# A change to a kernel

A Trainium2 kernel in raw Bass. Each change is traced through the code before it is run; then its result is given, and at the end why.

## The inputs

From the reference program:

~~~python
D_MODEL = 1024
BATCH = 1
SEQ = 512
DEPTH = 1
DEC_BATCH = 8
DEC_SEQ = 8
PAST_LEN = 1024
PAGE_SIZE = 128
GLA_HEADS = 4
GLA_DK = 64
GLA_DV = 128
GLA_GATE_RANK = 16
GLA_TAU = 16.0
GLA_CHUNK = 64
NSA_HEADS = 8
NSA_KV_HEADS = 2
NSA_GROUP = NSA_HEADS // NSA_KV_HEADS
NSA_HD = 64
CMP_LEN = 32
CMP_STRIDE = 16
SEL_BLOCK = 64
N_SEL = 8
WINDOW = 512
NSA_QBLOCK = 128
N_EXPERTS = 32
TOP_K = 4
D_EXPERT = 1024
SWIGLU_LIMIT = 7.0
SWIGLU_ALPHA = 1.702
MOE_BLOCK = 128
RMS_EPS = 1e-6
NEG_INF = -1e30
FORCE_SCORE = 1e4
GLA_QK_WIDTH = GLA_HEADS * GLA_DK
GLA_WIDTH = GLA_HEADS * GLA_DV
NSA_WIDTH = NSA_HEADS * NSA_HD
NSA_KV_WIDTH = 2 * NSA_KV_HEADS * NSA_HD
IN_SPLITS = (GLA_QK_WIDTH, GLA_QK_WIDTH, GLA_WIDTH, GLA_WIDTH, GLA_GATE_RANK,
             NSA_WIDTH, NSA_KV_WIDTH, NSA_KV_WIDTH, NSA_KV_WIDTH, 3 * NSA_HEADS)
D_IN = sum(IN_SPLITS)
MIX_WIDTH = GLA_WIDTH + NSA_WIDTH
kernel_name = "hymba_gla_nsa_moe_adaln_step"
~~~

The reference program's inputs, by name, type and shape:

~~~text
x_prompt: float32 [1, 512, 1024]
x_sample: float32 [8, 8, 1024]
c_prompt: float32 [1, 1024]
c_sample: float32 [8, 1024]
cache_cmp: float32 [1, 80, 128, 2, 2, 64]
cache_sel: float32 [1, 80, 128, 2, 2, 64]
state_win: float32 [1, 8, 512, 2, 2, 64]
state_gla: float32 [1, 8, 4, 64, 128]
page_table: int32 [8, 8]
w_ada: float32 [1, 1024, 6144]
b_ada: float32 [1, 6144]
g_mix: float32 [1, 1024]
g_ffn: float32 [1, 1024]
w_in: float32 [1, 1024, 2856]
w_a2: float32 [1, 16, 256]
b_a: float32 [1, 256]
g_gla: float32 [1, 128]
phi_pe: float32 [1, 2, 32, 64]
phi_w: float32 [1, 2, 2048, 64]
w_out: float32 [1, 1024, 1024]
w_router: float32 [1, 1024, 32]
b_router: float32 [1, 32]
w_gate: float32 [1, 32, 1024, 1024]
b_gate: float32 [1, 32, 1024]
w_up: float32 [1, 32, 1024, 1024]
b_up: float32 [1, 32, 1024]
w_down: float32 [1, 32, 1024, 1024]
b_down: float32 [1, 32, 1024]
g_final: float32 [1024]
~~~

## The kernel

This version passes the check below. Parts that the changes do not touch are left out, as marked.

~~~python
from contextlib import ExitStack
import numpy as np
import concourse.bass as bass
from concourse import mybir
F32 = mybir.dt.float32
F32R = mybir.dt.float32r
BF16 = mybir.dt.bfloat16
I32 = mybir.dt.int32
U32 = mybir.dt.uint32
ALU = mybir.AluOpType
ACT = mybir.ActivationFunctionType
AX = mybir.AxisListType
P = 128
D = 1024
KT = D // P
SEQ = 512
NSEQ, TS = 8, 8
NTOK = SEQ + NSEQ * TS
TILES = [(t * P, P) for t in range(SEQ // P)] + [(SEQ, NSEQ * TS)]
NT = len(TILES)
ST = NT - 1
PAST, PAGE = 1024, 128
GH, DK, DV, GRANK, CHUNK = 4, 64, 128, 16, 64
KVH, GRP, HD = 2, 4, 64
NE, TOPK, DE = 32, 4, 1024
# ... lines 26 to 30 left out
ARENA = 53200
# ... lines 32 to 41 left out
NCMP_P = SEQ // GAPS - 1
NCMP_S = PAST // GAPS - 1
# ... lines 44 to 46 left out
    cols, parts, at = {}, [], 0
# ... lines 48 to 81 left out
CONST_COLS, CONST_ARRAY, N_CONST_A, N_CONST_B = constants()
class Core:
    def __init__(self, nc, ctx, io):
        self.nc, self.ctx, self.io = nc, ctx, io
        self.arena_at = (nc.sbuf_base + 31) // 32 * 32
        self.arena = ctx.enter_context(nc.sbuf_tensor("arena", [P, ARENA], F32))
        self.psum = ctx.enter_context(nc.psum_tensor("banks", [P, 8, 512], F32))
        self.top = 0
        self.sems, self.carried = [], []
    def sem(self, name, carry=False):
        s = self.nc.alloc_semaphore(name=name)
        (self.carried if carry else self.sems).append(s)
        return s
# ... lines 95 to 98 left out
    def named(self, name, at, words):
        return self.nc.alloc_sbuf_tensor_at(name, [P, words], F32, offset=self.arena_at + 4 * at)
    def take(self, words):
        at = self.top
        self.top += (words + 7) // 8 * 8
        return self.arena[:, at:at + words]
    def const(self, name):
        at, n = CONST_COLS[name]
        return self.consts[:, at:at + n]
class Stack:
    def __init__(self, core, at, end, tensor=None):
        self.tensor, self.at, self.end = core.arena if tensor is None else tensor, at, end
    def take(self, words):
        at = self.at
        self.at += (words + 7) // 8 * 8
        assert self.at <= self.end, (self.at, self.end)
        return self.tensor[:, at:at + words]
def linker(engine, sem, count=None):
    count = [0] if count is None else count
    def link(ins):
        count[0] += 1
        ins.then_inc(sem, 1)
        engine.wait_ge(sem, count[0])
    return link
# ... lines 123 to 125 left out
def project(core):
    nc, io, ps = core.nc, core.io, core.psum
    mod, proj, x, consts = core.mod, core.proj, core.x, core.consts
    ident = core.const("ident")
    own = Stack(core, core.z0, ARENA)
    CH = KT * CW
# ... lines 132 to 145 left out
    gT, stat = own.take(KT), own.take(2 * NT)
    pr = core.proj_flat
    c9, cexp, junk = pr[0:9, 0:D], pr[0:9, D:2 * D], pr[:, 2 * D:3 * D]
# ... lines 149 to 164 left out
    C_PS, ADA, XT = 0, 1, 4
    s_const, s_c, s_x, s_b, s_g = (core.sem(n) for n in ("const_in", "c_in", "x_in", "b_ada_in", "g_mix_in"))
# ... lines 167 to 172 left out
    s_one, s_rstd, s_xn, s_xT, s_xTa, s_xTd = (core.sem(n) for n in ("sumsq_filled", "rstd_ready", "x_normed", "normedT_ps", "normedT_by_act", "normedT_by_dve"))
# ... lines 174 to 178 left out
    s_dve, s_act = core.sem("dve_p1"), core.sem("act_p1")
    core.s_const = s_const
    core.mod_d = nc.dram_tensor("modulation", [9, 6 * D], F32).ap()
    core.s_modout = core.sem("mod_out", carry=True)
# ... lines 183 to 448 left out
QN, KSF, KWF, GQF, GKF, GAF, NF = 0, 4, 5, 6, 8, 10, 11
def gla(core):
    nc, io, ps = core.nc, core.io, core.psum
    proj, feat, mix = core.proj, core.feat, core.mix
    ident = core.const("ident")
    own = Stack(core, core.z0, core.z1 - 2 * DV - NSEQ * 2 * DV)
    CH = SEQ // CHUNK
# ... lines 456 to 473 left out
    s_out = core.s_state_out = core.sem("state_out", carry=True)
# ... lines 475 to 479 left out
    s_atp, s_att, s_u, s_s, s_o = (core.sem(n) for n in ("att_ps", "att_ready", "upd_ps", "state_ready", "o_ps"))
    s_kb, s_ub, s_dec, s_sb = (core.sem(n) for n in ("kb_ready", "updb_ps", "stateb_decayed", "stateb_ready"))
    s_osb, s_sq, s_ssq, s_er, s_gate = (core.sem(n) for n in ("o_copied", "o_squared", "o_sumsq", "r_sigmoid", "gate_ready"))
    s_dve, s_act = core.sem("dve_p2"), core.sem("act_p2")
    core.s_kvout = core.sem("kv_stored", carry=True)
    core.n_kvout = 0
# ... lines 486 to 490 left out
        bank, i, _ = KEYS[t]
# ... lines 492 to 552 left out
        def _(pool):
            pool.memset(att, 0.0).then_inc(s_zero, 1)
            pool.memset(qdb, 0.0).then_inc(s_zero, 1)
            pool.wait_ge(s_zero, 2)
            pool.memset(proj[64:P, ST, C_GV:C_GV + 512], 0.0).then_inc(s_zero, 1)
            pool.wait_ge(core.s_pageno, 16)
            pool.wait_ge(s_zero, 3)
            pool.memset(r4, 1.0).then_inc(s_zero, 1)
            for i, page in page_numbers(core, pool, 1, range(SLOTS // 2)):
                load_page(core, pool, 1, i, page)
# ... lines 563 to 851 left out
NTILE = NSEQ * PAST // (2 * PAGE)
SUBS = PAST // GAPS
def page_buffers(core):
    own = Stack(core, 0, core.z_consts)
    core.phi = own.take(2 * GAPS * P).rearrange("p (c l n) -> p c l n", c=2, l=GAPS)
    early = own.take(SLOTS // 2 * 512).rearrange("p (u n) -> p u n", u=SLOTS // 2)
    core.pages = [early[:, i, :] for i in range(SLOTS // 2)]
    core.pe_in = own.take(P)
    core.page_no = own.take(64).bitcast(I32)
    core.r4 = own.take(2 * GH * NT).rearrange("p (a t h) -> p a t h", a=2, t=NT)
    core.s_phi, core.s_pageno = (core.sem(n, carry=True) for n in ("phi_in", "page_numbers_in"))
    core.s_page = [[core.sem(f"page_in{i}_{u}", carry=True) for u in range(2)] for i in range(SLOTS)]
# ... lines 864 to 870 left out
def compress(core):
    nc, io, ps = core.nc, core.io, core.psum
    proj, ident = core.proj, core.const("ident")
    own = Stack(core, core.z0, core.z1)
    NB = NCMP_S
    core.kc = own.take((NSEQ + 1) * NB).rearrange("p (s n) -> p s n", n=NB)
    core.vc = own.take((NSEQ + 1) * P).rearrange("p (s n) -> p s n", n=P)
    kc, vc = core.kc, core.vc
    core.z_att = own.at
    phi, pe_in = core.phi, core.pe_in
    late = own.take(SLOTS // 2 * 512).rearrange("p (u n) -> p u n", u=SLOTS // 2)
    core.pages = pages = core.pages + [late[:, i, :] for i in range(SLOTS // 2)]
    HALF = NSEQ // 2
# ... lines 884 to 896 left out
    s_acc, s_part, s_whole, s_kc, s_vt = (core.sem(n) for n in ("sums_ps", "other_half_moved", "halves_added", "kc_ready", "vT_ready"))
# ... lines 898 to 901 left out
        src = ps[:, n % 4, :]
# ... lines 903 to 913 left out
        seqs, nb = (1, NCMP_P) if i == NSEQ else (HALF, NCMP_S)
# ... lines 915 to 917 left out
    s_norm, s_sq, s_ssq, s_ln, s_rs = (core.sem(n) for n in ("gla_normed", "gla_squared", "gla_sumsq", "gla_log", "gla_rstd"))
    r4, mix = core.r4, core.mix
    sq = own.take(2 * 512).rearrange("p (t d) -> p t d", t=2)
    with nc.Block() as block:
        @block.sync
        def _(sp):
            for i0 in range(SLOTS // 2, NTILE, 4):
                for i, page in page_numbers(core, sp, 0, range(i0, i0 + 4)):
                    if i >= SLOTS:
                        sp.wait_ge(s_tr, number[("tile", i - SLOTS)] + 1)
                    load_page(core, sp, 0, i, page)
            sp.wait_ge(core.s_kvout, core.n_kvout)
            sp.wait_ge(core.s_state_out, 32)
        @block.gpsimd
        def _(pool):
            for i0 in range(SLOTS // 2, NTILE, 4):
                for i, page in page_numbers(core, pool, 1, range(i0, i0 + 4)):
                    if i >= SLOTS:
                        pool.wait_ge(s_tr, number[("tile", i - SLOTS)] + 1)
                    load_page(core, pool, 1, i, page)
# ... lines 938 to 984 left out
        def _(act):
# ... lines 986 to 996 left out
            def finish(half):
                for c, dst in enumerate((kc, vT)):
                    act.wait_ge(s_whole, 4 * half + 2 * c + 2)
                    if half == 0 and c == 0:
                        act.wait_ge(s_whole, 4)
                    pe_bias = whole[:, 0, c, SUB_PE:SUB_PE + 1]
                    out = dst[:, HALF * half:HALF * (half + 1), 0:NCMP_S]
                    blocks = whole[:, half, c, 0:HALF * SUBS].rearrange("p (s n) -> p s n", n=SUBS)[:, :, 0:NCMP_S]
                    act.activation(out, blocks, ACT.Identity, bias=pe_bias).then_inc(s_vt if c else s_kc, 1)
                    if half == 0:
                        act.activation(dst[:, NSEQ, 0:NCMP_P], whole[:, 0, c, SUB_P:SUB_P + NCMP_P], ACT.Identity,
                                       bias=pe_bias).then_inc(s_vt if c else s_kc, 1)
# ... lines 1009 to 1026 left out
        def _(dve):
            def add_halves(half):
                n = subs(half)
                for g in range(4):
                    c, h = divmod(g, 2)
                    dve.wait_ge(s_part, 4 * half + g + 1)
                    rows = slice(64 * h, 64 * h + 64)
                    dve.tensor_tensor(whole[rows, half, c, 0:n - 1], ps[rows, 4 + g, h:n - 1 + h],
                                      part[rows, c, 1 - h:n - h], ALU.add).then_inc(s_whole, 1)
            def finish_mix(t):
                n = TILES[t][1]
                o = mix[0:n, t, 0:512]
                o4 = o.rearrange("p (h v) -> p h v", h=GH)
                dve.tensor_tensor(o4, o4, bcast(r4[0:n, 1, t, :], 2, DV), ALU.mult).then_inc(s_norm, 1)
                dve.wait_ge(s_norm, t + 1)
                dve.tensor_tensor(o, o, mix[0:n, t, 512:1024], ALU.mult)
            for n in range(1, FIRST, 2):
                evacuate(dve, n, dve.tensor_copy).then_inc(s_trd, 1)
                if n == 3:
                    o = mix[:, ST - 2:ST, 0:512]
                    dve.tensor_tensor(sq, o, o, ALU.mult).then_inc(s_sq, 1)
                if n == 5:
                    dve.wait_ge(s_sq, 1)
                    dve.reduce_sum(r4[:, 0, ST - 2:ST, :], sq.rearrange("p t (h v) -> p t h v", h=GH), AX.X).then_inc(s_ssq, 1)
                if n >= 9:
                    if n == 9:
                        dve.wait_ge(s_rs, 1)
                    finish_mix(n // 2 - 4)
            add_halves(0)
            for n in range(FIRST + 1 - FIRST % 2, LAST, 2):
                evacuate(dve, n, dve.tensor_copy).then_inc(s_trd, 1)
            add_halves(1)
            if LAST % 2 == 1:
                evacuate(dve, LAST, dve.tensor_copy).then_inc(s_trd, 1)
# ... lines 1061 to 1063 left out
    core.z_past = core.z1 - 4 * PAST // PAGE * 256 - 64
    top = Stack(core, core.z_past, core.z1)
    core.table = top.take(64).bitcast(I32)
    core.sel = top.take(4 * PAST // PAGE * 256).rearrange("p (u k n) -> p u k n", u=4, k=PAST // PAGE)
    core.win = core.proj[:, 0:ST, 0:SEQ // P * 256].rearrange("p u (k n) -> p u k n", k=SEQ // P)
    core.s_table = core.sem("table2_in", carry=True)
    more = core.feat.rearrange("p i n -> p (i n)")[:, GQF * NTOK:GQF * NTOK + 2 * SEQ // P * 256]
    core.more_win = more.rearrange("p (u k n) -> p u k n", u=2, k=SEQ // P)
    core.s_sel = [core.sem(f"sel_in{i}", carry=True) for i in range(HELD)]
    core.s_win = [core.sem(f"old_win_in{i}", carry=True) for i in range(HELD)]
# ... lines 1074 to 1091 left out
def prompt_attention(core):
    nc, io, ps = core.nc, core.io, core.psum
    proj, feat, mix, ident, kc, vc = core.proj, core.feat, core.mix, core.const("ident"), core.kc, core.vc
    past_buffers(core)
    own = Stack(core, core.z_att, core.z_past)
    core.gates = own.take(NT * 24).rearrange("p (t n) -> p t n", t=NT)
    core.identb = own.take(P // 2).bitcast(BF16)
    core.maskb = own.take((P + 256 + 8 + 8 * NCMP_P) // 2).bitcast(BF16)
    core.z_samp = own.at
    gates, identb, maskb = core.gates, core.identb, core.maskb
# ... lines 1102 to 1113 left out
    SC = HD ** -0.5
# ... lines 1115 to 1121 left out
    s_o, s_oc, s_back, s_ou = (core.sem(n) for n in ("poT_ps", "poT_copied", "po_ps", "po_used"))
    s_dve = core.sem("dve_p4")
# ... lines 1124 to 1138 left out
    with nc.Block() as block:
        @block.gpsimd
        def _(pool):
            for h in range(KVH):
                rows = slice(64 * (1 - h), 64 * (1 - h) + 64)
                pool.memset(kzc[rows, h * NCMP_P:(h + 1) * NCMP_P], 0.0).then_inc(s_zero, 1)
            pool.wait_ge(core.s_table, 16)
            for b in range(1, HELD, 2):
                load_past(core, pool, b, past_numbers(core, pool, b))
        @block.sync
        def _(sp):
            sp.dma_start(core.table[0:1, 0:NSEQ * PAST // PAGE],
                         core.io["page_table"].rearrange("b n -> (b n)").unsqueeze(0)).then_inc(core.s_table, 16)
            sp.wait_ge(core.s_table, 16)
            for b in range(0, HELD, 2):
                load_past(core, sp, b, past_numbers(core, sp, b))
        @block.scalar
        def _(act):
            def copy(o, s):
                return act.activation(o, s, ACT.Copy)
            act.activation(gates[:, 0:ST, :], proj[:, 0:ST, C_NG:C_NG + 24], ACT.Exp, scale=-1.0)
            act.activation(gates[0:64, ST, :], proj[0:64, ST, C_NG:C_NG + 24], ACT.Exp, scale=-1.0).then_inc(s_ge, 1)
            def exp_cmp(u):
                act.wait_ge(s_mc, u + 1)
                for h in range(KVH):
                    last = act.activation(pc[:, u % 2, h, :], ps[:, BACK, CMP + h * NCMP_P:CMP + (h + 1) * NCMP_P], ACT.Exp,
                                          scale=SC, bias=mx[:, u % 2, h:h + 1], accum_out=su[:, u % 2, h:h + 1])
                last.then_inc(s_pc, 1)
            def exps(u, b):
                nk = keys_of(u)
                act.wait_ge(s_m[b], u + 1)
                for h in range(KVH):
                    i = 2 + 2 * b + h
                    last = act.activation(pp[:, u % 2, b, h, 0:nk], ps[:, 2 * b + h, 0:nk], ACT.Exp, scale=SC,
                                          bias=mx[:, u % 2, i:i + 1], accum_out=su[:, u % 2, i:i + 1])
                last.then_inc(s_p[b], 1)
            def copy_out(u):
                act.wait_ge(s_o, u + 1)
                copy(oT, ps[:, OUT, 0:3 * P].rearrange("p (b n) -> p b n", b=3)).then_inc(s_oc, 1)
            exp_cmp(0)
            exps(0, 0)
            exps(0, 1)
            for u in range(NU):
                if u >= 1:
                    copy_out(u - 1)
                for r in (2, 4):
                    move(act, u, r, copy).then_inc(s_pta, 1)
                if u + 1 < NU:
                    exp_cmp(u + 1)
                    exps(u + 1, 0)
                    exps(u + 1, 1)
            copy_out(NU - 1)
        @block.vector
        def _(dve):
# ... lines 1193 to 1198 left out
            at = 0
# ... lines 1200 to 1234 left out
            def finish(u):
                t, g = divmod(u, GRP)
                dve.wait_ge(s_back, u + 1)
                o = ps[:, BACK, 0:6 * HD].rearrange("p (b n) -> p b n", b=6)
                dve.tensor_tensor(tmp, o, bcast(co[:, u % 2, :], 2, HD), ALU.mult).then_inc(s_ou, 1)
                dve.wait_ge(s_ou, u + 1)
                dst = mix[:, t, 512:1024].rearrange("p (h g d) -> p g h d", h=KVH, g=GRP)[:, g]
                link(dve.tensor_tensor(dst, tmp[:, 0:2, :], tmp[:, 2:4, :], ALU.add))
                link(dve.tensor_tensor(dst, dst, tmp[:, 4:6, :], ALU.add))
# ... lines 1244 to 1263 left out
        def _(pe):
# ... lines 1265 to 1307 left out
            def values(u):
                if u >= 1:
                    pe.wait_ge(s_oc, u)
                nb = u // GRP + 1
# ... lines 1312 to 1350 left out
def sample_attention(core):
    nc, io, ps = core.nc, core.io, core.psum
    proj, feat, mix, ident, kc, vc = core.proj, core.feat, core.mix, core.const("ident"), core.kc, core.vc
    gates, identb, maskb = core.gates, core.identb, core.maskb
    own = Stack(core, core.z_samp, core.z1 - 4 * PAST // PAGE * 256 - 64)
# ... lines 1356 to 1360 left out
    NU, SC = NSEQ // 2, HD ** -0.5
# ... lines 1362 to 1375 left out
    core.nsa_d = nsa_d = nc.dram_tensor("nsa_rows", [KVH, GRP, NSEQ, TS, HD], F32).ap()
# ... lines 1377 to 1393 left out
    core.s_rout = s_rout = [core.sem(f"res_out{u}", carry=True) for u in range(2)]
    s_dve = core.sem("dve_p5")
    def evacuate(eng, n, copy):
        kind, i, r = rounds[n]
        src = ps[:, T0 + n % 3, :]
        eng.wait_ge(s_tr, n + 1)
        if kind == "p":
            rows = 64 if r == 2 else P
            nb = 3 if r == 2 else 4
# ... lines 1403 to 1409 left out
    with nc.Block() as block:
        @block.sync
        def _(sp):
            sp.dma_start(gate_d, gates[0:R, ST, :]).then_inc(s_gd, 16)
            sp.wait_ge(s_gd, 16)
            for b in range(NSEQ):
                sp.dma_start(grow[64 * (b % 2):64 * (b % 2) + 64, b // 2, :],
                             gate_d[TS * b:TS * b + TS, :].rearrange("t (q b) -> q t b", b=3)).then_inc(s_gr, 16)
            for b in range(HELD, NSEQ, 2):
                pages = past_numbers(core, sp, b)
                sp.wait_ge(s_pv, (b - HELD) // 2 + 1)
                load_past(core, sp, b, pages)
            for i in range(NU):
                sp.wait_ge(s_res, i + 1)
                for s in range(2):
                    for h in range(KVH):
                        sp.dma_start(nsa_d[h, :, 2 * i + s, :, :],
                                     res[64 * s + 32 * h:64 * s + 32 * h + 32, i % 2, h * HD:(h + 1) * HD]
                                     ).then_inc(s_rout[i % 2], 16)
        @block.gpsimd
        def _(pool):
            pool.memset(qs, 0.0).then_inc(s_zero, 1)
            pool.memset(pc, 0.0).then_inc(s_zero, 1)
            for i in range(NU):
                b = 2 * i + HELD + 1
                if b < NSEQ:
                    pages = past_numbers(core, pool, b)
                    pool.wait_ge(s_pv, i + 1)
                    load_past(core, pool, b, pages)
        @block.scalar
        def _(act):
# ... lines 1441 to 1462 left out
            for i in range(NU):
                last = act.activation(pc[:, i, 0:NCMP_S], ps[:, O, CMP + i * NCMP_S:CMP + (i + 1) * NCMP_S], ACT.Exp, scale=SC,
                                      bias=mxc[:, i:i + 1], accum_out=suc[:, i:i + 1])
# ... lines 1466 to 1560 left out
        def _(pe):
# ... lines 1562 to 1570 left out
            def keys(i):
                for r in range(6):
# ... lines 1573 to 1580 left out
                    for k in range(4):
                        src = past_page(core, b, 4 * q + k)[:, 0:P] if q < 2 else past_window(core, b)[:, k, 0:P]
# ... lines 1583 to 1613 left out
            def values(i):
# ... lines 1615 to 1617 left out
                def group(br, terms):
# ... lines 1619 to 1657 left out
def routing_tables(core):
    words = 3 * 512
    own = Stack(core, 0, words, core.named("routing", core.z_consts - words, words))
    core.xg = own.take(D)
    core.row_of, core.weight_of = own.take(NSLOT).bitcast(I32), own.take(NSLOT)
    core.tokens, core.none = own.take(1).bitcast(I32), own.take(1).bitcast(I32)
    core.blocks = own.take(NSLOT + 5).bitcast(I32)
    core.eye, core.unit = own.take(P), own.take(1)
    core.s_xg = core.sem("rows_gathered", carry=True)
def write_table(core, dve, link, k0, k1, bank):
    src = core.psum[:, bank, 0:2 * (k1 - k0)].rearrange("p (w k) -> p w k", w=2)
# ... lines 1669 to 1684 left out
    pool.indirect_dma_start(core.xg, None, core.h2_d, bass.IndirectOffsetOnAxis(ap=core.tokens.bitcast(U32), axis=0),
                            bounds_check=NTOK - 1, oob_is_err=False).then_inc(core.s_xg, 16)
def output_and_router(core):
    nc, io, ps = core.nc, core.io, core.psum
    x, mix, ident = core.x, core.mix, core.const("ident")
    routing_tables(core)
    own = Stack(core, core.pf, core.z1)
    core.gate2 = own.take(2 * D).rearrange("p (w n) -> p w n", w=2)
    core.z_moe = own.at
    mixT = own.take(KT * NTOK).rearrange("p (k n) -> p k n", k=KT)
    wout = own.take(KT * D).rearrange("p (k n) -> p k n", k=KT)
    gate2 = core.gate2
    core.w, core.mats, core.s_w = expert_weights(core)
# ... lines 1698 to 1710 left out
    gffn, br, junk = own.take(D), own.take(NE), own.take(D)
# ... lines 1712 to 1715 left out
    stat = own.take(2 * NT)
# ... lines 1717 to 1723 left out
    cnt, nover, oend, ones = (own.take(NE) for _ in range(4))
# ... lines 1725 to 1738 left out
    core.ffn_d = nc.dram_tensor("ffn_rows", [NTOK, D], F32).ap()
# ... lines 1740 to 1746 left out
    s_dve, s_act, s_pool = core.sem("dve_p6"), core.sem("act_p6"), core.sem("pool_p6")
    s_x, s_first = [core.sem(f"x_again_in{t}") for t in range(NT)], core.sem("first_rows_ready")
# ... lines 1749 to 1753 left out
    with nc.Block() as block:
        @block.sync
        def _(sp):
# ... lines 1757 to 1764 left out
            def load_x(t):
                t0, n = TILES[t]
                src = io["x_prompt"][0, t0:t0 + n, :] if t < ST else io["x_sample"].rearrange("b t d -> (b t) d")
# ... lines 1768 to 1776 left out
            for s in range(NSEQ):
                rows = slice(TS * s, TS * s + TS)
                sp.dma_start(ex[rows, 1, :, :].rearrange("p v n -> p (v n)"),
                             core.mod_d[1 + s:2 + s, 2 * D:5 * D].to_broadcast([TS, 3 * D])).then_inc(s_exps, 16)
# ... lines 1781 to 1784 left out
            sp.dma_start(gate2[:, 0, :], core.mod_d[0:1, 5 * D:6 * D].to_broadcast([P, D])).then_inc(s_gate2, 16)
# ... lines 1786 to 1789 left out
            for t0, n in TILES:
                sp.dma_start(core.ffn_d[t0:t0 + n, :], zero[0:n, :]).then_inc(s_zo, 16)
# ... lines 1792 to 1803 left out
        def _(pool):
            link = linker(pool, s_pool)
            pool.memset(zero, 0.0).then_inc(s_zero, 1)
            pool.memset(core.none, 0).then_inc(s_first, 1)
            pool.memset(core.xg, 0.0).then_inc(s_first, 1)
            pool.wait_ge(s_b, 48)
            for a in range(3):
                if a < 2:
                    link(pool.tensor_copy(bparts[:, a, :], b32))
                    link(pool.tensor_tensor(b32, b32, bparts[:, a, :], ALU.subtract))
                else:
                    pool.tensor_copy(bparts[:, a, :], b32).then_inc(s_bp, 1)
            pool.wait_ge(s_bp, 1)
            pool.dma_start(core.bias_d.rearrange("e q a m n -> (e q) (a m n)"), bparts.rearrange("p a n -> p (a n)")
                           ).then_inc(s_bo, 16)
            pool.wait_ge(s_first, 2)
            pool.wait_ge(s_tab, 1)
            pool.tensor_tensor(core.tokens, core.row_of[:, 0:1], core.none, ALU.add).then_inc(s_first, 1)
            pool.wait_ge(s_first, 3)
            for u in range(2):
                pool.wait_ge(s_h2o[u], 16 * ((NT + 1 - u) // 2))
            gather_rows(core, pool)
            pool.wait_ge(s_bo, 16)
# ... lines 1827 to 1918 left out
        def _(act):
# ... lines 1920 to 1931 left out
            def weights(t):
                n = TILES[t][1]
                act.wait_ge(s_nv, t + 1)
                act.activation(wt[0:n, t, :], v8[0:n, t, 0:TOPK], ACT.Exp, bias=nv0[0:n, t:t + 1],
                               accum_out=wsum[0:n, t:t + 1]).then_inc(s_ew, 1)
            preload()
            for t, (t0, n) in enumerate(TILES):
                if t == ST:
                    act.wait_ge(s_yp, NT)
                    act.activation(junk[0:n, 512:1024], ps[64:64 + n, 4, :], ACT.Copy).then_inc(s_upper, 1)
# ... lines 1942 to 1945 left out
                link(act.activation(stat[0:n, NT + t:NT + t + 1], stat[0:n, t:t + 1], ACT.Ln,
                                    scale=1.0 / D, bias=core.const("eps")[0:n, :]))
                act.activation(stat[0:n, NT + t:NT + t + 1], stat[0:n, NT + t:NT + t + 1], ACT.Exp,
                               scale=-0.5).then_inc(s_rs, 1)
# ... lines 1950 to 1956 left out
        def _(dve):
# ... lines 1958 to 1960 left out
            dve.tensor_copy(onesb, bcast(core.const("one")[:, 0], 1, P)).then_inc(s_wb, 1)
# ... lines 1962 to 2018 left out
            for t, (t0, n) in enumerate(TILES):
# ... lines 2020 to 2036 left out
                dve.wait_ge(s_x[t], 16)
# ... lines 2038 to 2043 left out
                dve.wait_ge(s_rs, t + 1)
# ... lines 2045 to 2067 left out
            one = slice(0, 1)
            link(dve.tensor_tensor(cmpk[one], bcast(oend[one, :], 1, OVER), bcast(core.const("iota_k")[one, 0:OVER], 2, NE),
                                   ALU.is_le))
            link(dve.tensor_reduce(ek[one, NE:NSLOT], cmpk[one], AX.X, ALU.add))
            link(dve.tensor_scalar(ek[one, NE:NSLOT], ek[one, NE:NSLOT], float(NE - 1), None, ALU.min))
            for i in range(5):
                link(dve.tensor_scalar(ek[one, NSLOT + i:NSLOT + i + 1], oend[one, NE - 1:NE], float(NE - i), None, ALU.add))
            dve.tensor_copy(core.blocks[one, :], ek[one, :])
# ... lines 2076 to 2078 left out
QK = KT // 4
N_SPLIT = 2 * 4 * QK * D + 4 * KT * P
LANDING = 6
def expert_weights(core):
    words = ARENA - N_SPLIT - core.z_moe
    core.moe = Stack(core, 0, words, core.named("expert_buffers", core.z_moe, words))
    w = core.moe.take(LANDING * QK * D).rearrange("p (s k n) -> p s k n", s=LANDING, k=QK)
    core.moe.end = LANDING * QK * D + 5 * D
    core.z_late = core.z_moe + core.moe.end
    mats = [core.io[n].rearrange("a e (p k) n -> (a e) p k n", k=KT) for n in ("w_gate", "w_up", "w_down")]
    return w, mats, [core.sem(f"w_in{i}", carry=True) for i in range(LANDING)]
def load_quarter(core, sp, e, m, q, place):
    sp.dma_start(core.w[:, place, :, :],
                 core.mats[m][bass.ds(e, 1), :, q * QK:(q + 1) * QK, :].rearrange("e p k n -> (e p) k n")
# ... lines 2093 to 2114 stand in the diff
    s_xg = core.s_xg
    s_ones, s_rowo, s_xtp, s_xh, s_xt = (core.sem(n) for n in (
        "ones_ready", "weights_taken", "xT_ps", "xT_rounded", "xT_split"))
    s_g, s_u, s_sig, s_a, s_atp, s_ah, s_at = (core.sem(n) for n in (
        "gate_read", "up_read", "sigmoid", "act_ready", "aT_ps", "aT_rounded", "aT_split"))
    s_y, s_yo, s_t = core.sem("down_read"), core.sem("rows_added"), core.sem("swiglu_part")
    s_tok = core.sem("tokens_taken")
# ... lines 2122 to 2128 stand in the diff
    def first_of(prev):
        return 8 + 12 * prev
    def landed(j, prev):
# ... lines 2132 to 2137 left out
    with nc.Block() as block:
        @block.sync
        def _(sp):
            def expert(k):
                return sp.value_load(blocks[0:1, bass.ds(k, 1)], min_val=0, max_val=NE - 1)
            def biases(m, e, used):
                if used is not None:
                    sp.wait_ge(s_used, used)
                for c in range(2):
                    r0 = bias_row(m, c)
                    sp.dma_start(bias[r0:r0 + 3, m // 2, :].rearrange("a (q n) -> a q n", q=2),
# ... lines 2149 to 2173 left out
            nb, nb1 = used_blocks(sp, 2)
            step(1, 0)
            with sp.Fori(2, nb) as k:
                step(k, k - 1)
# ... lines 2178 to 2186 stand in the diff
            def take_waits(sem, n):
                if not is_zero(n):
                    pool.wait_ge(sem, n)
                pool.tensor_tensor(sums[s_sum.index(sem)], one, one, ALU.add).then_inc(sem, 1)
            def gather(k):
# ... lines 2192 to 2194 left out
                pool.wait_ge(s_xtp, k)
                take_waits(s_sum[0], k - 1)
                gather_rows(core, pool)
            def take_row(n, done):
                if not is_zero(done):
                    pool.wait_ge(s_yo, 16 * done)
                pool.tensor_tensor(row_out, core.row_of[:, bass.ds(done, 1)], none, ALU.add).then_inc(s_rowo, 1)
                pool.tensor_tensor(weight_out, core.weight_of[:, bass.ds(done, 1)], none.bitcast(F32), ALU.add).then_inc(s_rowo, 1)
            def add_rows(n, done):
                pool.wait_ge(s_rowo, 2 * n)
                pool.wait_ge(s_y, n)
                take_waits(s_sum[1], done)
                pool.indirect_dma_start(core.ffn_d, bass.IndirectOffsetOnAxis(ap=row_out.bitcast(U32), axis=0), y, None,
                                        bounds_check=NTOK - 1, oob_is_err=False, compute_op=ALU.add).then_inc(s_yo, 16)
            for k in range(1, 4):
                gather(k)
            take_row(1, 0)
            add_rows(1, 0)
            pool.wait_ge(s_tab, 1)
            with pool.Fori(4, nb) as k:
# ... lines 2215 to 2223 stand in the diff
                pe.wait_ge(s_bias[m], 32 * n)
                for c in range(2):
                    r0 = bias_row(m, c)
                    pe.matmul(ps[:, bank + c, :], ones[r0:r0 + 3, :], bias[r0:r0 + 3, m // 2, :], start=True, stop=False)
# ... lines 2228 to 2241 left out
            def turn(src, sem):
                v = src.rearrange("s (p k) -> s k p", k=KT)
                for kt in range(KT):
                    last = pe.transpose(ps[:, TB + kt // 4, (kt % 4) * P:(kt % 4 + 1) * P], v[:, kt, :], ident)
# ... lines 2246 to 2267 left out
            def down(n, done, before):
# ... lines 2269 to 2271 left out
                else:
                    pe.wait_ge(s_y, done)
# ... lines 2274 to 2277 left out
            nb, nb1, nb2, _ = used_blocks(pe)
# ... lines 2279 to 2281 left out
            def overflow():
                pe.wait_ge(s_over, 1)
                for t, (t0, n) in enumerate(TILES):
                    for j in range(TOPK):
                        last = pe.matmul(ps[:, DB, 0:2 * OVER], core.at_row[0:n, t, j, :],
# ... lines 2287 to 2299 left out
            with pe.Fori(2, nb1) as k:
                step(k, k - 1)
            step(nb1, nb2, last=True)
# ... lines 2303 to 2308 stand in the diff
                v, quarter, number = landed(j, prev)
                act.wait_ge(s_w[quarter % LANDING], 16 * (quarter // LANDING + 1) + (0 if prev is None else 32 * prev))
                if not (prev is None and j < RING_Q):
                    act.wait_ge(s_used, number - (RING_Q - 1))
                act.activation(high[:, j % RING_Q].bitcast(F32R), v, ACT.Copy).then_inc(s_high, 1)
            def rounded(dst, sem):
                act.activation(dst.bitcast(F32R), ps[:, TB:TB + 2, :].rearrange("p b n -> p (b n)"), ACT.Copy).then_inc(sem, 1)
            def rows_T(k):
                act.wait_ge(s_xtp, k + 1)
# ... lines 2318 to 2321 left out
            def sigmoid(k):
                act.wait_ge(s_g, k + 1)
                act.activation(s, g, ACT.Sigmoid, scale=ALPHA).then_inc(s_sig, 1)
            def weigh(n, done, used):
                act.wait_ge(s_used, used)
                act.wait_ge(s_rowo, 2 * n)
                if not is_zero(done):
                    act.wait_ge(s_yo, 16 * done)
                act.activation(y, ps[:, DB:DB + 2, :].rearrange("p b n -> p (b n)"), ACT.Copy, scale=weight_out
                               ).then_inc(s_y, 1)
# ... lines 2332 to 2335 left out
            nb, nb1, nb2, _ = used_blocks(act)
# ... lines 2337 to 2357 left out
            step(1, 0)
            with act.Fori(2, nb1) as k:
                step(k, k - 1)
# ... lines 2361 to 2366 stand in the diff
            dve.memset(ones, 1.0).then_inc(s_ones, 1)
            def rest_part(j, prev):
                v, _, number = landed(j, prev)
                dve.wait_ge(s_high, number + 1)
                dve.tensor_tensor(rest[:, j % RING_Q].bitcast(F32R), v, high[:, j % RING_Q], ALU.subtract).then_inc(s_rest, 1)
            def rest_T(hi, lo, sem, n, out):
                dve.wait_ge(sem, n)
                dve.tensor_tensor(lo.bitcast(F32R), ps[:, TB:TB + 2, :].rearrange("p b n -> p (b n)"), hi, ALU.subtract).then_inc(out, 1)
            def read_gate(k, used):
# ... lines 2376 to 2378 left out
                dve.tensor_scalar(g, ps[:, GB:GB + 2, :].rearrange("p b n -> p (b n)"), LIMIT, None, ALU.min).then_inc(s_g, 1)
            def read_up(k, used):
# ... lines 2381 to 2383 left out
                dve.tensor_scalar(u, ps[:, UB:UB + 2, :].rearrange("p b n -> p (b n)"), -LIMIT, LIMIT, ALU.max, ALU.min
# ... lines 2385 to 2396 left out
            place_overflow(core, dve, linker(dve, s_dve, dve_count)).then_inc(s_over, 1)
# ... lines 2398 to 2405 left out
            def step(k, prev, last=False):
                at = first_of(prev)
                for j in range(4, 7):
                    rest_part(j, prev)
                read_gate(k, at + 4)
                if is_zero(prev):
                    dve.wait_ge(s_ob, 1)
                    write_table(core, dve, linker(dve, s_dve, dve_count), NE, NSLOT, DB).then_inc(s_tab, 1)
# ... lines 2414 to 2417 left out
                read_up(k, at + 8)
# ... lines 2419 to 2423 left out
                    rest_part(j, k)
            step(1, 0)
            with dve.Fori(2, nb1) as k:
# ... lines 2427 to 2487 stand in the diff
KV = (2, KVH, HD)
OUTPUTS = [(1, SEQ, D), (NSEQ, TS, D), (1, 1, SEQ) + KV, (1, 1, SEQ) + KV, (1, 1, SEQ) + KV, (1, 1, GH, DK, DV),
           (1, NSEQ, TS) + KV, (1, NSEQ, TS) + KV, (1, NSEQ, SEQ) + KV, (1, NSEQ, GH, DK, DV)]
ZONE = ARENA - 22464 - NT * D - NF * NTOK
def build(nc, io, stages=None):
    with ExitStack() as ctx:
# ... lines 2494 to 2496 left out
        core.z_consts = core.top
        core.consts = core.take(N_CONST_A + N_CONST_B)
        core.pf = core.top
# ... lines 2500 to 2502 left out
        mixed = Stack(core, core.z1, ARENA)
        core.mix = mixed.take(NT * D).rearrange("p (t d) -> p t d", t=NT)
        core.feat = mixed.take(NF * NTOK).rearrange("p (i n) -> p i n", i=NF)
        for stage in stages or STAGES:
            stage(core)
            core.stage_done()
def kernel(**inputs):
# ... lines 2510 to 2513 left out
    for name in INPUTS:
        a = np.ascontiguousarray(inputs[name])
        arrays["in_" + name] = a
        io[name] = nc.dram_tensor("in_" + name, a.shape, mybir.dt.from_np(a.dtype), kind="ExternalInput").ap()
    arrays["consts"] = CONST_ARRAY
    io["consts"] = nc.dram_tensor("consts", CONST_ARRAY.shape, F32, kind="ExternalInput").ap()
    for i, shape in enumerate(OUTPUTS):
        io[f"out_{i}"] = nc.dram_tensor(f"out_{i}", shape, F32, kind="ExternalOutput").ap()
# ... lines 2522 to 2524 left out
~~~

## The check

Each version is built for the chip and then run in the instruction-level simulator with its race detector on. The run must end, and the outputs must be finite and agree with the reference within bounds. A version can fail by a data race, a semaphore race, a deadlock, NaN or inf, wrong values, a read of memory that it has not written, or a refusal by the build. The simulator fills memory that was never written with NaN and refuses most reads of bytes that still belong to an earlier tile.

## Change 1, to the kernel above

~~~diff
--- before.py
+++ after.py
@@ -2093,22 +2093,27 @@
                  ).then_inc(core.s_w[place], 16)
 RING_Q = 4
 def experts(core):
-    nc, ps = core.nc, core.psum
+    nc, io, ps = core.nc, core.io, core.psum
     blocks = core.blocks
     n_split = N_SPLIT
     split = core.named("split", ARENA - N_SPLIT, N_SPLIT)
     high, rest = [split[:, i * RING_Q * QK * D:(i + 1) * RING_Q * QK * D].rearrange("p (s k n) -> p s k n", s=RING_Q, k=QK)
                   for i in range(2)]
     xh, xl, ah, al = (split[:, n_split - (4 - i) * KT * P:n_split - (3 - i) * KT * P] for i in range(4))
-    own = core.moe
+    at = [core.z_moe + core.moe.at]
+    def own(name, words):
+        start = at[0]
+        at[0] += (words + 7) // 8 * 8
+        assert at[0] <= core.z_late
+        return core.named(name, start, words)[:, 0:words]
     ident, one = core.eye, core.unit
     w, s_w = core.w, core.s_w
-    bias = own.take(2 * 512 // 2).bitcast(BF16).rearrange("p (m n) -> p m n", m=2)
-    ones = own.take(P // 2).bitcast(BF16)
+    bias = own("block_biases", 2 * 512 // 2).bitcast(BF16).rearrange("p (m n) -> p m n", m=2)
+    ones = own("bias_ones", P // 2).bitcast(BF16)
     xg, tokens, none = core.xg, core.tokens, core.none
-    g, u, s, y = (own.take(D) for _ in range(4))
-    sums = [own.take(1), own.take(1)]
-    row_out, weight_out = own.take(1).bitcast(I32), own.take(1)
+    g, u, s, y = (own(name, D) for name in ("gates", "ups", "sigmoids", "weighed"))
+    sums = [own(f"wait_taken{i}", 1) for i in range(2)]
+    row_out, weight_out = own("block_rows", 1).bitcast(I32), own("block_weights", 1)
     GB, UB, DB, TB = 0, 2, 4, 6
     s_bias = [core.sem(f"bias_in{i}") for i in range(3)]
     s_high, s_rest, s_used = (core.sem(n) for n in ("quarters_rounded", "quarters_split", "quarters_used"))
@@ -2122,7 +2127,17 @@
     s_ob, s_tab, s_dve = core.sem("overflow_ps"), core.sem("overflow_table"), core.sem("dve_p7")
     s_over = core.sem("overflow_placed")
     dve_count = [0]
-    sums_buffers(core)
+    x, gate2, iota, eps = core.x, core.gate2, core.const("iota_p"), core.const("eps")
+    f = Stack(core, core.z_late, ARENA - N_SPLIT).take(NT * D).rearrange("p (t d) -> p t d", t=NT)
+    gfin, hot, junk, yg = xg, g[:, 0:NTOK], s, u
+    stat, row, rowf, rowt = own("final_stat", 2 * NT), own("ln_before", 1), own("last_rows", 1), own("last_rows_by_tile", NT)
+    FINAL = [ST] + list(range(ST))
+    GROUPS = [FINAL[0:3], FINAL[3:]]
+    BANK = {ST: GB, 0: UB, 1: TB, 2: DB, 3: GB}
+    s_f = [core.sem(f"sums_in{t}") for t in range(NT)]
+    s_gf, s_part, s_hot, s_yg, s_last, s_read = (core.sem(n) for n in (
+        "g_final_in", "x_without_last", "last_rows_marked", "last_rows_gated", "last_rows_ps", "last_rows_read"))
+    s_x, s_rs, s_o, s_out, s_act = (core.sem(n) for n in ("x_final", "rstd3_ready", "out_ready", "out_stored", "act_p7"))
     s_sum = [core.sem("gather_allowed"), core.sem("add_allowed")]
     def bias_row(m, c):
         return 64 * (m % 2) + 32 * c
@@ -2178,9 +2193,18 @@
             e = expert(nb1)
             quarters(2, e, nb1, 0)
             biases(2, e, first_of(nb1))
-            sp.wait_ge(s_yo, 16 * nb)
-            for t, (t0, n) in enumerate(TILES):
-                sp.dma_start(core.f[0:n, t, :], core.ffn_d[t0:t0 + n, :]).then_inc(core.s_f[t], 16)
+            sp.wait_ge(s_yo, 16 * nb1)
+            for t in FINAL:
+                t0, n = TILES[t]
+                sp.dma_start(f[0:n, t, :], core.ffn_d[t0:t0 + n, :]).then_inc(s_f[t], 16)
+            sp.wait_ge(s_xtp, nb)
+            sp.dma_start(gfin, io["g_final"].unsqueeze(0).to_broadcast([P, D])).then_inc(s_gf, 16)
+            for i, t in enumerate(FINAL):
+                t0, n = TILES[t]
+                sp.wait_ge(s_o, i + 1)
+                dst = io["out_0"][0, t0:t0 + n, :] if t < ST else io["out_1"].rearrange("b t d -> (b t) d")
+                sp.dma_start(dst, f[0:n, t, :]).then_inc(s_out, 16)
+            sp.wait_ge(s_out, 16 * NT)
         @block.gpsimd
         def _(pool):
             nb, nb1, nb2, nb3 = used_blocks(pool)
@@ -2215,9 +2239,10 @@
                 gather(k)
                 take_row(k - 2, k - 3)
                 add_rows(k - 2, k - 3)
-            for n, done in ((nb2, nb3), (nb1, nb2), (nb, nb1)):
+            for n, done in ((nb2, nb3), (nb1, nb2)):
                 take_row(n, done)
                 add_rows(n, done)
+            take_row(nb, nb1)
         @block.tensor
         def _(pe):
             def start_with_bias(m, n, bank):
@@ -2303,6 +2328,19 @@
             pe.wait_ge(s_a, nb)
             turn(u, s_atp)
             down(nb, nb1, first_of(nb1))
+            def last_rows(t, src):
+                t0, n = TILES[t]
+                for c in range(2):
+                    last = pe.matmul(ps[0:n, BANK[t] + c, :], hot[:, t0:t0 + n], src[:, c * 512:(c + 1) * 512], start=True, stop=True)
+                last.then_inc(s_last, 1)
+            pe.wait_ge(s_hot, NT)
+            pe.wait_ge(s_y, nb)
+            last_rows(ST, y)
+            pe.wait_ge(s_yg, 1)
+            for t in range(ST):
+                if t == 3:
+                    pe.wait_ge(s_read, 1)
+                last_rows(t, yg)
         @block.scalar
         def _(act):
             def high_part(j, prev):
@@ -2361,6 +2399,24 @@
             step(nb1, nb2, last=True)
             acts_T(nb)
             weigh(nb, nb1, first_of(nb1) + 4)
+            link = linker(act, s_act)
+            link(act.activation(row, one, ACT.Ln))
+            for i, group in enumerate(GROUPS):
+                for t in group:
+                    n = TILES[t][1]
+                    act.wait_ge(s_x, FINAL.index(t) + 1)
+                    link(act.activation(junk[0:n, :], x[0:n, t, :], ACT.Square, accum_out=stat[0:n, t:t + 1]))
+                for t in group:
+                    n = TILES[t][1]
+                    last = act.activation(stat[0:n, NT + t:NT + t + 1], stat[0:n, t:t + 1], ACT.Ln, scale=1.0 / D,
+                                          bias=eps[0:n, :])
+                link(last)
+                for t in group:
+                    n = TILES[t][1]
+                    act.activation(stat[0:n, NT + t:NT + t + 1], stat[0:n, NT + t:NT + t + 1], ACT.Exp, scale=-0.5
+                                   ).then_inc(s_rs, 1)
+                if i == 0:
+                    link(act.activation(row, one, ACT.Ln))
         @block.vector
         def _(dve):
             nb, nb1, nb2, _ = used_blocks(dve)
@@ -2427,61 +2483,39 @@
                 step(k, k - 1)
             step(nb1, nb2, last=True)
             rest_T(ah, al, s_ah, nb, s_at)
-def sums_buffers(core):
-    core.f = Stack(core, core.z_late, ARENA - N_SPLIT).take(NT * D).rearrange("p (t d) -> p t d", t=NT)
-    core.s_f = [core.sem(f"sums_in{t}", carry=True) for t in range(NT)]
-def combine(core):
-    nc, io = core.nc, core.io
-    x, gate2 = core.x, core.gate2
-    own = Stack(core, ARENA - N_SPLIT, ARENA)
-    f = core.f
-    junk, gfin = own.take(2 * D).rearrange("p (u d) -> p u d", u=2), own.take(D)
-    out = own.take(NT * D).rearrange("p (t d) -> p t d", t=NT)
-    stat = own.take(2 * NT)
-    s_gf, s_one, s_x, s_rs, s_o, s_out, s_act, s_dve = (core.sem(n) for n in (
-        "g_final_in", "stat_filled", "x_final", "rstd3_ready", "out_ready", "out_stored", "act_p8", "dve_p8"))
-    s_f = core.s_f
-    GROUPS = [(0, 3), (3, NT)]
-    with nc.Block() as block:
-        @block.sync
-        def _(sp):
-            sp.dma_start(gfin, io["g_final"].unsqueeze(0).to_broadcast([P, D])).then_inc(s_gf, 16)
+            link = linker(dve, s_dve, dve_count)
+            for t in FINAL:
+                n = TILES[t][1]
+                dve.wait_ge(s_f[t], 16)
+                link(dve.tensor_tensor(f[0:n, t, :], f[0:n, t, :], gate2[0:n, int(t == ST), :], ALU.mult))
+                dve.tensor_tensor(x[0:n, t, :], x[0:n, t, :], f[0:n, t, :], ALU.add).then_inc(s_part, 1)
+            dve.wait_ge(s_rowo, 2 * nb)
+            link(dve.tensor_copy(rowf, row_out))
             for t, (t0, n) in enumerate(TILES):
-                sp.wait_ge(s_o, t + 1)
-                dst = io["out_0"][0, t0:t0 + n, :] if t < ST else io["out_1"].rearrange("b t d -> (b t) d")
-                sp.dma_start(dst, out[0:n, t, :]).then_inc(s_out, 16)
-            sp.wait_ge(s_out, 16 * NT)
-        @block.scalar
-        def _(act):
-            link = linker(act, s_act)
-            act.wait_ge(s_one, 1)
-            for a, b in GROUPS:
-                for t in range(a, b):
-                    n = TILES[t][1]
-                    act.wait_ge(s_x, t + 1)
-                    last = act.activation(junk[0:n, t % 2, :], x[0:n, t, :], ACT.Square, accum_out=stat[0:n, t:t + 1])
-                    link(last)
-                r = stat[:, NT + a:NT + b]
-                link(act.activation(r, stat[:, a:b], ACT.Ln, scale=1.0 / D, bias=core.const("eps")))
-                act.activation(r, r, ACT.Exp, scale=-0.5).then_inc(s_rs, 1)
-        @block.vector
-        def _(dve):
-            link = linker(dve, s_dve)
-            dve.memset(stat, 1.0).then_inc(s_one, 1)
+                link(dve.tensor_scalar(rowt[:, t:t + 1], rowf, float(-t0), None, ALU.add))
+                dve.tensor_scalar(hot[:, t0:t0 + n], iota[:, 0:n], rowt[:, t:t + 1], None, ALU.is_equal
+                                  ).then_inc(s_hot, 1)
+            dve.wait_ge(s_part, NT)
+            dve.wait_ge(s_y, nb)
+            dve.tensor_tensor(yg, y, gate2[:, 0, :], ALU.mult).then_inc(s_yg, 1)
             def finish(t):
                 n = TILES[t][1]
-                dve.scalar_tensor_tensor(out[0:n, t, :], x[0:n, t, :], stat[0:n, NT + t:NT + t + 1], gfin[0:n, :],
+                dve.scalar_tensor_tensor(f[0:n, t, :], x[0:n, t, :], stat[0:n, NT + t:NT + t + 1], gfin[0:n, :],
                                          ALU.mult, ALU.mult).then_inc(s_o, 1)
-            for t, (t0, n) in enumerate(TILES):
-                dve.wait_ge(s_f[t], 16)
-                link(dve.tensor_tensor(f[0:n, t, :], f[0:n, t, :], gate2[0:n, int(t == ST), :], ALU.mult))
-                dve.tensor_tensor(x[0:n, t, :], x[0:n, t, :], f[0:n, t, :], ALU.add).then_inc(s_x, 1)
+            for i, t in enumerate(FINAL):
+                n = TILES[t][1]
+                added = ps[0:n, BANK[t]:BANK[t] + 2, :].rearrange("p b n -> p (b n)")
+                dve.wait_ge(s_last, i + 1)
+                if t == ST:
+                    dve.tensor_tensor(f[0:n, t, :], added, gate2[0:n, 1, :], ALU.mult).then_inc(s_read, 1)
+                    dve.wait_ge(s_read, 1)
+                    added = f[0:n, t, :]
+                dve.tensor_tensor(x[0:n, t, :], x[0:n, t, :], added, ALU.add).then_inc(s_x, 1)
             dve.wait_ge(s_gf, 16)
-            for i, (a, b) in enumerate(GROUPS):
+            for i, t in enumerate(FINAL):
                 dve.wait_ge(s_rs, i + 1)
-                for t in range(a, b):
-                    finish(t)
-STAGES = [project, gla, compress, prompt_attention, sample_attention, output_and_router, experts, combine]
+                finish(t)
+STAGES = [project, gla, compress, prompt_attention, sample_attention, output_and_router, experts]
 INPUTS = ["x_prompt", "x_sample", "c_prompt", "c_sample", "cache_cmp", "cache_sel", "state_win", "state_gla",
           "page_table", "w_ada", "b_ada", "g_mix", "g_ffn", "w_in", "w_a2", "b_a", "g_gla", "phi_pe", "phi_w", "w_out",
           "w_router", "b_router", "w_gate", "b_gate", "w_up", "b_up", "w_down", "b_down", "g_final"]
~~~

### Trace

1. The hunks in order.
 - Allocation in `experts`: `own` becomes a function making one named tensor per buffer from `core.z_moe + core.moe.at`.
 - New names: `f` (formerly in `sums_buffers`), `gfin = xg`, `hot = g[:, 0:NTOK]`, `junk = s`, `yg = u`, small `stat`, `row`, `rowf`, `rowt`, the orders `FINAL` and `GROUPS`, map `BANK`, and new semaphores.
 - SP: `s_yo` wait falls from `16 * nb` to `16 * nb1`; loads of `f`, `gfin`; stores from `f`.
 - Pool: the last `add_rows` goes, `take_row(nb, nb1)` stays.
 - PE: `last_rows` matmuls into banks 0 to 7.
 - ACT: norm statistics. DVE: gating, one-hot, final sum and scale. `combine` and its stage go.

2. Space. `core.moe.at` is 6·2·1024 = 12288 words and `z_late` lies 12288 + 5120 = 17408 words above `z_moe`. The new takes are 512 + 64 + 4·1024 = 4672, `sums` 16, `row_out` and `weight_out` 16, `stat` 10 rounded to 16, and `row`, `rowf`, `rowt` 8 each: 4744 words. 4744 ≤ 5120, so the assert holds with 376 words (1504 bytes) left. `f` has the same 5120 words from `z_late` as before.

3. Does dropping the last scatter leave a row uncounted or a wait unmet? With nb blocks, adds 1..nb1 each raise `s_yo` by 16, so its final value is 16·nb1. Remaining waits are `16 * done` with done ≤ nb1, and SP's `16 * nb1`. All are reachable. At that value every earlier DMA has landed, each add being issued after its predecessor's full count through `take_row`. SP then reads `ffn_d`, and nothing writes it later.

4. Is `weigh(nb, nb1, ...)` still fed? It waits `s_rowo >= 2 * nb`; `take_row(nb, nb1)` supplies increments 2nb-1 and 2nb after `s_yo >= 16 * nb1`, which also protects `row_out` from the prior scatter's read. `weigh` waits the same count before overwriting `y`.

5. One-hot. Row r gives `rowt[:, t] = r - t0`, compared with `iota[:, 0:n]`. For r = 130: tile 0 gives 130 (no match in 0..127), tile 1 gives 2 (match). For r = 520: tile 3 gives 136 (none), tile 4 gives 8 (match). A padding row at or above 576 gives 64 or more in tile 4, no match. The int32-to-fp32 copy is exact at this size. The definition of `iota_p` is left out; the use needs a column index of 128 columns.

6. Can an unmatched slot spoil a sum as 0·NaN? `core.xg` is memset to 0.0 and rows out of bounds retain earlier gathered data, so the activations are finite. `weight_of` comes from tables written by `write_table`; its details are left out, but it is copied from PSUM matmul results. No printed line gives a NaN.

7. Overwrite of `g` by `hot`. ACT reads `g` last in `sigmoid(nb1)`, and the DVE product follows. PE transposes `u` after `s_a >= nb`, ACT rounds it, and DVE's `rest_T(ah, al, s_ah, nb, s_at)` waits on that. `hot` is written after it, so both old readers are finished. The same chain finishes PE's read of `u` before `yg`. `junk = s` is written by ACT after `s_x`, which follows DVE's last use of `s`.

8. `gfin = xg`. The gather indices stop at nb-1 and PE's last transposes raise `s_xtp` to nb. SP waits `s_xtp >= nb` before the DMA, so neither a gather nor the transpose overlaps it. DVE waits `s_gf >= 16` before reading.

9. PSUM, in PE order.
 - ST uses banks 0-1: the last gate read preceded `s_a`, already awaited by PE.
 - Tile 0 uses 2-3: the last up read also preceded `s_a`.
 - Tile 1 uses 6-7: ACT's rounding preceded `s_ah`, and DVE's `rest_T` preceded `s_yg`, which PE awaits.
 - Tile 2 uses 4-5: ACT's weighing raised `s_y` to nb, awaited.
 - Tile 3 reuses 0-1: `pe.wait_ge(s_read, 1)` follows DVE's read of ST.
 DVE reads tile i only after `s_last >= i + 1`. The Trainium skill's PSUM page says engines sharing a bank and quadrant must be kept apart and that matmuls complete in order; both match. Each matmul is 512 columns, one bank, with `start=True`.

10. Matmul operands. `hot[:, t0:t0+n]` is [128 slots, n tokens], the source [128, 512], output [n, 512]: the slot sum per token. Both are fp32 in SBUF. For prompt tiles, `gate2[:, 0, :]` is one row broadcast over partitions, so gating `y` by slot is equivalent. For ST the gate differs per token and is applied to the output rows instead, in `f[0:n, t, :]`.

11. DVE hazards. Is `f` read before its product has landed? `link(...)` closes that. `rowf` and `rowt` are linked too. The partial `x` is protected by `s_part >= NT`, which also finishes the reads of `f` before ST reuses it; `s_read` closes ST's read-after-write. `finish` writes `f` after `s_rs`, which depends through ACT on `s_x`; SP stores only after `s_o`. `dve_count` is shared with the earlier linkers, so its numbering continues from first-step links; the omitted loop lines show no printed contradiction.

12. ACT. `GROUPS` is [4, 0, 1], [2, 3]; waits on `s_x` are 1, 2, 3 then 4, 5, matching DVE's order. Every Square is linked. The group's last Ln is awaited before Exp; the Trainium skill's PSUM page calls the ScalarE queue strict FIFO, so the preceding Lns are before it. Partial rows are sliced by `0:n`, so the lost `memset(stat, 1.0)` feeds no read. `s_rs` rises 1..5 in `FINAL` order and DVE waits i+1.

13. Cycle test. DVE's wait on `s_f` comes after its final `rest_T`; it needs block nb1 only. PE's `down(nb)` needs no later DVE work. ACT weighs before waiting on `s_x`. PE waits `s_hot`, which needs `s_rowo` and the `f` loads, neither waiting on PE's new code. `s_yg` needs `s_y`, raised without `last_rows`. SP issues every `f` load before waiting `s_o`. No cycle appears.

14. Forecast: a pass. The riskiest new access is tile 3's overwrite of banks 0-1, closed by `pe.wait_ge(s_read, 1)`. Residual risk lies in the omitted `iota_p` definition and table values.

Verdict before the run: it passes the check (chance of passing: 80 in 100).

### Result

The version passed the check. It also gave the right result on a Trainium2 chip.

## Why change 1 passed

A near version read memory that it had not written, or went out of bounds:

~~~text
RuntimeError: Attempt to read data for sbuf tensor ffn_gates_7872 (id: 23) accessed memory that's potentially conflicting with
  - arena (line 87, 
~~~

From that version to this one:

~~~diff
--- before.py
+++ after.py
@@ -2101,13 +2101,18 @@
                   for i in range(2)]
     xh, xl, ah, al = (split[:, n_split - (4 - i) * KT * P:n_split - (3 - i) * KT * P] for i in range(4))
-    own = core.moe
+    at = [core.z_moe + core.moe.at]
+    def own(name, words):
+        start = at[0]
+        at[0] += (words + 7) // 8 * 8
+        assert at[0] <= core.z_late
+        return core.named(name, start, words)[:, 0:words]
     ident, one = core.eye, core.unit
     w, s_w = core.w, core.s_w
-    bias = own.take(2 * 512 // 2).bitcast(BF16).rearrange("p (m n) -> p m n", m=2)
-    ones = own.take(P // 2).bitcast(BF16)
+    bias = own("block_biases", 2 * 512 // 2).bitcast(BF16).rearrange("p (m n) -> p m n", m=2)
+    ones = own("bias_ones", P // 2).bitcast(BF16)
     xg, tokens, none = core.xg, core.tokens, core.none
-    g, u, s, y = (own.take(D) for _ in range(4))
-    sums = [own.take(1), own.take(1)]
-    row_out, weight_out = own.take(1).bitcast(I32), own.take(1)
+    g, u, s, y = (own(name, D) for name in ("gates", "ups", "sigmoids", "weighed"))
+    sums = [own(f"wait_taken{i}", 1) for i in range(2)]
+    row_out, weight_out = own("block_rows", 1).bitcast(I32), own("block_weights", 1)
     GB, UB, DB, TB = 0, 2, 4, 6
     s_bias = [core.sem(f"bias_in{i}") for i in range(3)]
@@ -2123,11 +2128,8 @@
     s_over = core.sem("overflow_placed")
     dve_count = [0]
-    assert core.z_late + NT * D <= ARENA - N_SPLIT
-    x, f = (core.named(name, at, NT * D).rearrange("p (t d) -> p t d", t=NT) for name, at in (("x_final", 0), ("sums", core.z_late)))
-    gate2 = core.named("ffn_gates", core.pf, 2 * D).rearrange("p (w n) -> p w n", w=2)
-    consts = core.named("first_consts", core.z_consts, N_CONST_A)
-    iota, eps = (consts[:, CONST_COLS[name][0]:sum(CONST_COLS[name])] for name in ("iota_p", "eps"))
+    x, gate2, iota, eps = core.x, core.gate2, core.const("iota_p"), core.const("eps")
+    f = Stack(core, core.z_late, ARENA - N_SPLIT).take(NT * D).rearrange("p (t d) -> p t d", t=NT)
     gfin, hot, junk, yg = xg, g[:, 0:NTOK], s, u
-    stat, row, rowf, rowt = own.take(2 * NT), own.take(1), own.take(1), own.take(NT)
+    stat, row, rowf, rowt = own("final_stat", 2 * NT), own("ln_before", 1), own("last_rows", 1), own("last_rows_by_tile", NT)
     FINAL = [ST] + list(range(ST))
     GROUPS = [FINAL[0:3], FINAL[3:]]
~~~

The pass holds where the moved final sum reads buffers filled by earlier stages. `core.gate2` was taken by a `Stack` on the arena in `output_and_router` and filled there by DMA. The passing version reads it as `gate2 = core.gate2`, and likewise takes `core.x` and `core.const(...)`, so writer and reader use one tensor.

The near version made a second tensor over those bytes, `core.named("ffn_gates", core.pf, 2 * D)`. Its message says that the read of `ffn_gates` conflicts with `arena`. The rule that fits the message, and the check's refusal of bytes that still belong to an earlier tile, is that most reads through an alias are refused where the bytes still belong to another tensor. `x_final` and `first_consts` were aliases of the same sort; a refusal of those is not run.

`f` now also comes from an arena `Stack`, and its loads, arithmetic and stores all use that name. The small buffers get their own names through `own(name, words)` and are written under them before being read. Why each had to leave `expert_buffers` is not shown by the cut message; by `words = ARENA - N_SPLIT - core.z_moe` that tensor's range also spans `f`.

Timing is kept by `sp.wait_ge(s_yo, 16 * nb1)`, `sp.wait_ge(s_xtp, nb)` and, for the reuse of banks 0-1, `pe.wait_ge(s_read, 1)`.

The trace in hindsight. Steps 3, 8, 9 and 13 carried the forecast: the scatter count, the reuse of `xg`, the banks and the absence of a cycle. Step 2 recounts to 4744 of 5120 words. No step asked under which tensor name `gate2`, `x` and the constants were written, which is where the near version failed. Step 12 leans on "strict FIFO" for the completion of the unlinked Lns before the awaited one. Steps 5 and 6 rested on left-out lines for `iota_p` and the table values, step 11 on left-out loop lines; the simulator and chip results settle the first two for the tested inputs.

To carry over. When a later stage takes over buffers of an earlier one in this kernel, check for each moved read that it uses the tensor name under which the bytes were written, besides checking the waits.
